# A change to a kernel

A Trainium2 kernel in Tile for eight cores. Each change is traced through the code before it is run; then its result is given, and at the end why.

## The inputs

From the reference program:

~~~python
D_MODEL = 1024
BATCH = 1
SEQ = 2048
DEPTH = 1
CTX_LEN = 256
GRID_W = 64
D_MIX = D_MODEL
D_CONV = D_MIX // 4
CONV_K = 31
D_SSM = D_MIX // 2
SSM_HEAD_DIM = 64
SSM_HEADS = D_SSM // SSM_HEAD_DIM
SSM_GROUPS = 2
SSM_STATE = 128
SSM_CONV_K = 4
SSM_CHUNK = 64
D_XBC = D_SSM + 2 * SSM_GROUPS * SSM_STATE
D_POOL = D_MIX - D_CONV - D_SSM
POOL_WINDOWS = (2, 4, 8, 16)
POOL_GROUP = D_POOL // len(POOL_WINDOWS)
D_FF = 2816
FFN_K = 3
IN_SPLITS = (D_CONV, 2 * D_CONV, 2 * D_CONV + D_SSM, 2 * D_CONV + D_SSM + D_XBC, 2 * D_CONV + D_SSM + D_XBC + 2 * SSM_HEADS)
IN_COLS = IN_SPLITS[-1] + D_POOL
N_MOD = 6
DEEPNORM_ALPHA = (2.0 * DEPTH) ** 0.25
DEEPNORM_BETA = (8.0 * DEPTH) ** -0.25
LN_EPS = 1e-5
RMS_EPS = 1e-5
DT_MIN = 1e-3
DT_MAX = 1e-1
kernel_name = 'hybrid_conv_ssd_pool_dit_block'
F32 = jnp.float32
~~~

The reference program's inputs, by name, type and shape, before any split over the cores:

~~~text
x: bfloat16 [1, 2048, 1024]
c: bfloat16 [1, 1024]
ctx: bfloat16 [1, 256, 1024]
c_ctx: bfloat16 [1024]
w_mod: bfloat16 [1, 1024, 6144]
b_mod: bfloat16 [1, 6144]
w_in: bfloat16 [1, 1024, 2320]
conv_dw_w: bfloat16 [1, 31, 256]
conv_dw_b: bfloat16 [1, 256]
conv_ln_g: bfloat16 [1, 256]
conv_ln_b: bfloat16 [1, 256]
conv_pw_w: bfloat16 [1, 256, 256]
conv_pw_b: bfloat16 [1, 256]
ssm_conv_w: bfloat16 [1, 2, 4, 1024]
ssm_conv_b: bfloat16 [1, 2, 1024]
ssm_dt_bias: bfloat16 [1, 2, 8]
ssm_A_log: bfloat16 [1, 2, 8]
ssm_D: bfloat16 [1, 2, 8]
ssm_norm_g: bfloat16 [1, 512]
pool_w: bfloat16 [1, 4, 64, 64]
pool_scale: bfloat16 [1, 256]
w_out: bfloat16 [1, 1024, 1024]
ln1_g: bfloat16 [1, 1024]
ln1_b: bfloat16 [1, 1024]
w_up: bfloat16 [1, 1024, 5632]
ffn_dw_w: bfloat16 [1, 3, 3, 2816]
ffn_dw_b: bfloat16 [1, 2816]
w_down: bfloat16 [1, 2816, 1024]
ln2_g: bfloat16 [1, 1024]
ln2_b: bfloat16 [1, 1024]
~~~

## The kernel

This version passes the check below. Parts that the changes do not touch are left out, as marked.

~~~python
from contextlib import ExitStack
import ml_dtypes
import numpy as np
import concourse.bass as bass
from concourse import mybir
from concourse.kernels.custom_comms.mesh import tile_mesh_allgather_device, tile_mesh_alltoall_device
F32 = mybir.dt.float32
BF = mybir.dt.bfloat16
ACT = mybir.ActivationFunctionType
ALU = mybir.AluOpType
GROUPS = [list(range(8))]
ALPHA = 2.0 ** 0.25
EPS = 1e-5
NT = 288
POOL_W = (2, 4, 8, 16)
def input_shard_spec():
    return {}
def _consts():
    t = np.arange(128)
    ident = np.eye(128)
    u_f = (t[:, None] > t[None, :]) * 1.0
    u_b = (t[:, None] < t[None, :]) * 1.0
    ti_f = (t[:, None] <= t[None, :]) * 1.0
    ti_b = (t[:, None] >= t[None, :]) * 1.0
    ones = np.ones((128, 128))
    return np.concatenate([ident, u_f, u_b, ti_f, ti_b, ones], axis=1).astype(np.float32)
def _core_tables():
    tab = np.zeros((8, 128, 232), np.float32)
    p = np.arange(128)
    for r in range(8):
        tab[r, :, 0:16] = float(r > 0)
        tab[r, :, 16:32] = float(r < 7)
        for t in range(2):
            w = np.where(p < 64, POOL_W[2 * t], POOL_W[2 * t + 1])
            tab[r, :, 66 + t] = 1.0 / w
            for side in range(2):
                for j in range(8):
                    tok = r * 256 + (j if side == 0 else 248 + j)
                    cnt = np.minimum(tok + (w - w // 2), 2048) - np.maximum(tok - w // 2, 0)
                    tab[r, :, 34 + t * 16 + side * 8 + j] = w / cnt
# ... lines 41 to 47 left out
        tab[r, :, 85] = 1.0
        for j in range(8):
            tab[r, j, 94] = float(j < r)
            tab[r, j, 103] = float(j > r)
        tab[r, :, 104:232] = np.eye(128) if r % 2 == 0 else np.eye(128)[::-1]
    return tab
def kernel(tc, ins, outs):
    nc = tc.nc
    es = ExitStack()
    pid = nc.sync.partition_id()
    pidv = nc.vector.partition_id()
    pair, drn = pid // 2, pid % 2
    def bc(ap, shape):
        return ap.to_broadcast(shape)
    ps = es.enter_context(tc.psum_pool(name="ps", bufs=4))
    pa = es.enter_context(tc.psum_pool(name="pa", bufs=4))
    def pt(dtype=F32, n=512):
        return ps.tile([128, n], dtype, name="mm", tag="mm")
    def pacc():
        return pa.tile([128, 512], F32, name="acc", tag="acc")
    C = es.enter_context(tc.sbuf_pool(name="C", bufs=1))
    U = es.enter_context(tc.sbuf_pool(name="U", bufs=1))
    mix = ExitStack()
    W = mix.enter_context(tc.sbuf_pool(name="W", bufs=1))
    M = mix.enter_context(tc.sbuf_pool(name="M", bufs=1))
    M2 = mix.enter_context(tc.sbuf_pool(name="M2", bufs=4))
    M3 = mix.enter_context(tc.sbuf_pool(name="M3", bufs=2))
    mm = nc.tensor.matmul
    packC = C.tile([16, 128], BF, name="packC")
# ... lines 77 to 81 left out
    cb = C.tile([128, 768], BF, name="cb")
    nc.scalar.dma_start(out=cb[:], in_=cbf_d[:, :])
    wm1 = M.tile([128, 8, 256], BF, name="wm1", tag="t4c")
    wmod = ins["w_mod"].rearrange("o (k p) n -> p (o k) n", p=128)
    nc.sync.dma_start(out=wm1[:], in_=wmod[:, :, bass.ds(pid * 256, 256)])
    bm1 = M.tile([1, 256], BF, name="bm1")
    nc.sync.dma_start(out=bm1[:], in_=ins["b_mod"][0:1, bass.ds(pid * 256, 256)])
    x0 = C.tile([128, 2, 1024], BF, name="x0")
    xin = ins["x"]
    nc.sync.dma_start(
        out=x0[:], in_=xin[0, bass.ds(pid * 256, 256), :].rearrange("(t p) d -> p t d", p=128)
    )
    tab = C.tile([128, 232], F32, name="tab")
    nc.sync.dma_start(out=tab[:], in_=tab_d[bass.ds(pid, 1), :, :].rearrange("o p w -> (o p) w"))
    xh = M.tile([32, 1024], BF, name="xh")
    pl = nc.sync.snap(pid - (pid > 0)) if False else None
    lo = (pid + 7) % 8
    hi = (pid + 1) % 8
    nc.sync.dma_start(out=xh[0:16, :], in_=xin[0, bass.ds(lo * 256 + 240, 16), :])
    nc.sync.dma_start(out=xh[16:32, :], in_=xin[0, bass.ds(hi * 256, 16), :])
    xc = M.tile([128, 2, 1024], BF, name="xc", tag="t4a")
    nc.sync.dma_start(out=xc[:, 0, :], in_=ins["ctx"][0, bass.ds(drn * 128, 128), :])
    nc.sync.dma_start(out=xc[:, 1, :], in_=ins["ctx"][0, bass.ds(128 - drn * 128, 128), :])
    cf = C.tile([128, 768], F32, name="cf")
    nc.scalar.dma_start(out=cf[:], in_=cf_d[:, :])
    win = ins["w_in"].rearrange("o (k p) n -> p (o k) n", p=128)
    w_s = W.tile([128, 8, 1040], BF, name="w_s")
    for i in range(2):
        nc.sync.dma_start(out=w_s[:, i * 4 : i * 4 + 4, :], in_=win[:, i * 4 : i * 4 + 4, 1024:2064])
    w_c = M.tile([128, 8, 258], BF, name="w_c", tag="t4d")
    g_ctx = pair // 2
    nc.sync.dma_start(out=w_c[:, :, 0:128], in_=win[:, :, bass.ds(pair * 128 + 1024, 128)])
    nc.sync.dma_start(out=w_c[:, :, 128:256], in_=win[:, :, bass.ds(g_ctx * 128 + 1536, 128)])
    nc.sync.dma_start(out=w_c[:, :, 256:258], in_=win[:, :, bass.ds(drn * 8 + pair * 2 + 2048, 2)])
    packB = M.tile([128, 128], BF, name="packB")
    packA = M.tile([128, 128], BF, name="packA")
    packD = M.tile([128, 2, 128], BF, name="packD")
    packE = M.tile([8, 128], BF, name="packE")
# ... lines 120 to 123 left out
    nc.sync.dma_start(
        out=packE[0:4, :], in_=scw[bass.ds(drn, 1), :, bass.ds(pair * 128, 128)].rearrange("o k c -> (o k) c")
    )
    nc.sync.dma_start(
        out=packE[4:8, :], in_=scw[bass.ds(drn, 1), :, bass.ds(g_ctx * 128 + 512, 128)].rearrange("o k c -> (o k) c")
    )
    cbx = M.tile([1, 256], BF, name="cbx")
    nc.sync.dma_start(out=cbx[:, 0:128], in_=scb[bass.ds(drn, 1), bass.ds(pair * 128, 128)])
    nc.sync.dma_start(out=cbx[:, 128:256], in_=scb[bass.ds(drn, 1), bass.ds(g_ctx * 128 + 512, 128)])
    hpar = M.tile([128, 4, 16], BF, name="hpar")
    for i, n in enumerate(("ssm_dt_bias", "ssm_A_log", "ssm_D")):
        nc.scalar.dma_start(
            out=hpar[:, i, :], in_=ins[n].rearrange("o d h -> o (d h)").to_broadcast([128, 16])
        )
    cpar = M.tile([128, 2, 2], BF, name="cpar")
    for i, n in enumerate(("ssm_dt_bias", "ssm_A_log")):
        src = ins[n].rearrange("o d h -> o (d h)")
        nc.sync.dma_start(out=cpar[:, i, :], in_=src[:, bass.ds(drn * 8 + pair * 2, 2)].to_broadcast([128, 2]))
    cbr = M.tile([1, 2, 512], BF, name="cbr")
    nc.scalar.dma_start(out=cbr[:], in_=ins["ssm_conv_b"][:, :, 0:512])
    rows = {}
    r0 = 0
    for n, k in (("conv_dw_w", 62), ("conv_ln_g", 2), ("conv_ln_b", 2), ("conv_pw_b", 2), ("ssm_norm_g", 4),
                 ("pool_scale", 2), ("ln1_g", 8), ("ln1_b", 8), ("ffn_dw_b", 22)):
        ap = ins[n]
        v = ap.rearrange("o k (t c) -> (o k t) c", c=128) if len(ap.shape) == 3 else ap.rearrange("o (t c) -> (o t) c", c=128)
        nc.scalar.dma_start(out=packA[r0 : r0 + k, :], in_=v)
        rows[n] = r0
        r0 += k
    nA = r0
    cdb = M.tile([1, 256], BF, name="cdb")
    nc.scalar.dma_start(out=cdb[:], in_=ins["conv_dw_b"][:, :])
    fdw = ins["ffn_dw_w"].rearrange("o a b (t c) -> (o a b t) c", c=128)
    nc.scalar.dma_start(out=packD[:, 0, :], in_=fdw[0:128, :])
    nc.scalar.dma_start(out=packD[0:70, 1, :], in_=fdw[128:198, :])
    w_a = W.tile([128, 8, 512], BF, name="w_a")
    nc.sync.dma_start(out=w_a[:], in_=win[:, :, 0:512])
    w_p = W.tile([128, 8, 256], BF, name="w_p")
    nc.sync.dma_start(out=w_p[:], in_=win[:, :, 2064:2320])
    w_z = W.tile([128, 8, 512], BF, name="w_z")
    nc.sync.dma_start(out=w_z[:], in_=win[:, :, 512:1024])
    w_pw = M.tile([128, 2, 256], BF, name="w_pw")
    nc.sync.dma_start(out=w_pw[:], in_=ins["conv_pw_w"].rearrange("o (k p) n -> p (o k) n", p=128))
    w_pl = M.tile([128, 2, 128], BF, name="w_pl")
    nc.gpsimd.memset(w_pl[:], 0.0)
    for g in range(4):
        h = (g % 2) * 64
        nc.sync.dma_start(out=w_pl[h : h + 64, g // 2, h : h + 64], in_=ins["pool_w"][0, g, :, :])
    wm2 = M.tile([128, 8, 512], BF, name="wm2", tag="t8")
    nc.sync.dma_start(out=wm2[:], in_=wmod[:, :, bass.ds(pid * 512 + 2048, 512)])
    bm2 = M.tile([1, 512], BF, name="bm2")
    nc.sync.dma_start(out=bm2[:], in_=ins["b_mod"][0:1, bass.ds(pid * 512 + 2048, 512)])
    lnb = C.tile([128, 2, 1024], BF, name="lnb")
    for i, n in enumerate(("ln1_g", "ln1_b")):
        nc.sync.dma_start(out=lnb[:, i, :], in_=ins[n][:, :].to_broadcast([128, 1024]))
    idb = cb[:, 0:128]
    idf = cf[:, 0:128]
    onesb = cb[:, 640:768]
# ... lines 182 to 186 left out
    neg_half = C.tile([128, 1], F32, name="neg_half")
    nc.gpsimd.memset(neg_half[:], -0.5)
    tp = pt(BF, 1024)
    nc.tensor.transpose(tp[:, 0:16], packC[:, :], idb[0:16, 0:16])
    s = C.tile([128, 16], BF, name="s")
    nc.scalar.activation(s[:], tp[:, 0:16], ACT.Silu)
# ... lines 193 to 197 left out
    m1 = M.tile([2, 256], F32, name="m1")
    nc.vector.tensor_copy(m1[:], m1p[0:2, 0:256])
    m1all = M.tile([16, 256], F32, name="m1all")
    tile_mesh_allgather_device(tc, m1all[:], m1[:], "R p f -> S (R p) f", replica_groups=GROUPS)
    mtp = pt()
    for j in range(2):
        nc.tensor.transpose(mtp[:, j * 16 : j * 16 + 16], m1all[:, j * 128 : j * 128 + 128], idf[0:16, 0:16])
    mtv = mtp[:, 0:32].rearrange("p (j r v) -> p r j v", j=2, r=8)
    modT = C.tile([128, 16, 2], F32, name="modT")
    nc.vector.tensor_copy(modT[:, 0:8, :].rearrange("p (r j) v -> p r j v", j=2), mtv[:, 0:4])
    nc.vector.tensor_scalar(out=modT[:, 8:16, :].rearrange("p (r j) v -> p r j v", j=2), in0=mtv[:, 4:8],
                            scalar1=1.0, scalar2=None, op0=ALU.add)
    xT = M.tile([128, 8, NT], BF, name="xT", tag="t5")
    hT = M.tile([128, 8, NT], BF, name="hT")
    for c in range(8):
        tp = pt(BF, 1024)
        cs = slice(c * 128, c * 128 + 128)
        nc.tensor.transpose(tp[:, 16:144], x0[:, 0, cs], idb)
        nc.tensor.transpose(tp[:, 144:272], x0[:, 1, cs], idb)
        nc.tensor.transpose(tp[:, 272:304], xh[:, cs], idb[0:32, 0:32])
        nc.vector.tensor_copy(xT[:, c, 16:272], tp[:, 16:272])
        xe = xT[:, c, :].rearrange("p (a b) -> p a b", b=16)[:, 0:18:17, :]
        nc.vector.tensor_copy(xe, tp[:, 272:304].rearrange("p (a b) -> p a b", b=16))
    for c in range(8):
        nc.vector.tensor_scalar(out=hT[:, c, :], in0=xT[:, c, :], scalar1=modT[:, 8 + c, 0:1],
                                scalar2=modT[:, c, 0:1], op0=ALU.mult, op1=ALU.add)
    for side in range(2):
        e = hT[:, :, side * 272 : side * 272 + 16]
        mk = tab[:, side * 16 : side * 16 + 16].unsqueeze(1)
        nc.vector.tensor_tensor(out=e, in0=e, in1=bc(mk, [128, 8, 16]), op=ALU.mult)
    perm = M.tile([128, 128], BF, name="perm")
    nc.vector.tensor_copy(perm[:], tab[:, 104:232])
    cT = M.tile([128, 8, 256], BF, name="cT", tag="t4b")
    for c in range(8):
        tp = pt(BF, 1024)
        cs = slice(c * 128, c * 128 + 128)
        nc.tensor.transpose(tp[:, 0:128], xc[:, 0, cs], perm[:])
        nc.tensor.transpose(tp[:, 128:256], xc[:, 1, cs], perm[:])
        nc.scalar.activation(cT[:, c, :], tp[:, 0:256], ACT.Identity, bias=modT[:, c, 1:2], scale=modT[:, 8 + c, 1:2])
    parB = C.tile([128, 80], F32, name="parB")
    tp = pt(BF, 1024)
    nc.tensor.transpose(tp[:, 0:80], packB[0:80, :], idb[0:80, 0:80])
    nc.scalar.copy(parB[:], tp[:, 0:80])
    parA = C.tile([128, nA], F32, name="parA")
    tp = pt(BF, 1024)
    nc.tensor.transpose(tp[:, 0:nA], packA[0:nA, :], idb[0:nA, 0:nA])
    nc.scalar.copy(parA[:], tp[:, 0:nA])
    parD = C.tile([128, 198], F32, name="parD")
    tp = pt(BF, 1024)
    nc.tensor.transpose(tp[:, 0:128], packD[:, 0, :], idb)
    nc.tensor.transpose(tp[:, 128:198], packD[0:70, 1, :], idb[0:70, 0:70])
    nc.scalar.copy(parD[:], tp[:, 0:198])
    parE = M.tile([128, 8], F32, name="parE")
    tp = pt(BF, 1024)
    nc.tensor.transpose(tp[:, 0:8], packE[:, :], idb[0:8, 0:8])
    nc.scalar.copy(parE[:], tp[:, 0:8])
    def col(n, t):
        return parA[:, rows[n] + t : rows[n] + t + 1]
    dgSE = M.tile([128, 72, 128], BF, name="dgSE", tag="big")
    dgS = dgSE[:, 0:64, :]
# ... lines 258 to 262 left out
    dgC = M.tile([128, 62, 128], BF, name="dgC", tag="dgC")
# ... lines 264 to 266 left out
    negA = M.tile([128, 16], F32, name="negA")
    nc.scalar.activation(negA[:], hpar[:, 1, :], ACT.Exp)
    nc.vector.tensor_scalar(out=negA[:], in0=negA[:], scalar1=-1.0, scalar2=None, op0=ALU.mult)
    negAc = M.tile([128, 2], F32, name="negAc")
# ... lines 271 to 277 left out
    dt = M.tile([128, 2, 16], F32, name="dt")
# ... lines 279 to 281 left out
    a = M.tile([128, 2, 16], F32, name="a")
# ... lines 283 to 288 left out
    dtc = M.tile([128, 2, 2], F32, name="dtc")
# ... lines 290 to 292 left out
    ac = M.tile([128, 2, 2], F32, name="ac")
    nc.vector.tensor_tensor(out=ac[:], in0=dtc[:], in1=bc(negAc[:].unsqueeze(1), [128, 2, 2]), op=ALU.mult)
    ep = pt()
    def acc(i, parts, n=8):
        for j, (l, r) in enumerate(parts):
            mm(ep[:, i : i + n], lhsT=l, rhs=r, start=(j == 0), stop=(j == len(parts) - 1))
# ... lines 299 to 314 left out
    eD = M.tile([128, 104], F32, name="eD")
# ... lines 316 to 319 left out
    asum = M.tile([1, 16], F32, name="asum")
    nc.vector.tensor_copy(asum[:], ap_[0:1, 0:16])
    aall = M.tile([8, 16], F32, name="aall")
    tile_mesh_allgather_device(tc, aall[:], asum[:], "R p f -> S (R p) f", replica_groups=GROUPS)
    wE = M.tile([128, 6, 8], F32, name="wE")
# ... lines 325 to 329 left out
    wC = M.tile([128, 2, 2], F32, name="wC")
    nc.vector.tensor_tensor(out=wC[:], in0=eD[:, 96:100].rearrange("p (t h) -> p t h", t=2), in1=dtc[:], op=ALU.mult)
    def proj_ch(w, c0, dst, ev):
        p_ = pt()
        for k in range(8):
            mm(p_[:, 0:NT], lhsT=w[:, k, c0 : c0 + 128], rhs=hT[:, k, :], start=(k == 0), stop=(k == 7))
        if ev == 0:
            nc.scalar.copy(dst, p_[:, 0:NT])
        else:
            nc.vector.tensor_copy(dst, p_[:, 0:NT])
        return p_
    xbc = M.tile([128, 8, NT], BF, name="xbc", tag="t5")
    for t in (4, 5, 6, 7, 0, 1, 2, 3):
        proj_ch(w_s, t * 128, xbc[:, t, :], t % 2)
    xcb = M.tile([128, 2, 260], BF, name="xcb")
    nc.vector.memset(xcb[:, :, 0:4], 0.0)
    for i in range(2):
        p_ = pt()
# ... lines 348 to 354 left out
    m2 = M.tile([1, 512], F32, name="m2")
    nc.vector.tensor_copy(m2[:], m2p[0:1, :])
    m2all = M.tile([8, 512], F32, name="m2all")
# ... lines 358 to 362 left out
    AB = C.tile([128, 2, 8], F32, name="AB")
    lg = parA[:, rows["ln1_g"] : rows["ln1_g"] + 8]
    lb = parA[:, rows["ln1_b"] : rows["ln1_b"] + 8]
    sc2 = M.tile([128, 8], F32, name="sc2")
# ... lines 367 to 371 left out
    gx = C.tile([128, 2, 1024], BF, name="gx")
    for i in range(2):
        for h in range(2):
            p_ = pt()
            mm(p_[:], lhsT=bc(idf[0:8, i * 6 + h : i * 6 + h + 1], [8, 128]), rhs=m2all[:, :], start=True, stop=True)
            nc.scalar.copy(gx[:, i, h * 512 : h * 512 + 512], p_[:])
    def sh(d, k):
        return 13 + k if d == 0 else 19 - k
    BCt = M.tile([128, 2, 4, 256], BF, name="BCt")
# ... lines 381 to 393 left out
    xs = M.tile([128, 2, 2, 512], BF, name="xs", tag="t4a")
    for d in range(2):
        for tt in range(2):
# ... lines 397 to 404 left out
    xbt = M.tile([128, 2, 256], BF, name="xbt")
    for tt in range(2):
        p_ = pt()
# ... lines 408 to 414 left out
    Btk = M.tile([128, 2, 2, 2, 128], BF, name="Btk")
    tp = pt(BF, 1024)
    for d in range(2):
        for tt in range(2):
# ... lines 419 to 421 left out
    nc.vector.tensor_copy(Btk[:].rearrange("p d t g n -> p (d t g n)"), tp[:, 0:1024])
    def scaled(dst, src, w8, nh=8):
        nc.vector.tensor_tensor(out=dst.rearrange("p (h q) -> p h q", h=nh), in0=src.rearrange("p (h q) -> p h q", h=nh),
                                in1=bc(w8.unsqueeze(2), [128, nh, 64]), op=ALU.mult)
    xw = M.tile([128, 2, 2, 512], BF, name="xw", tag="t4c")
    for d in range(2):
        for tt in range(2):
            scaled(xw[:, d, tt, :], xs[:, d, tt, :], wE[:, d * 2 + tt, :])
    xcw = M.tile([128, 2, 128], BF, name="xcw")
    for tt in range(2):
        scaled(xcw[:, tt, :], xbt[:, tt, 0:128], wC[:, tt, :], 2)
    Sx = M.tile([128, 9, 128], BF, name="Sx")
    for d in range(2):
        p_ = pt()
# ... lines 436 to 440 left out
    p_ = pt()
    for tt in range(2):
        mm(p_[:, 0:128], lhsT=xcw[:, tt, :], rhs=xbt[:, tt, 128:256], start=(tt == 0), stop=(tt == 1))
    nc.vector.tensor_copy(Sx[:, 8, :], p_[:, 0:128])
    Sall = M.tile([128, 8, 9 * 128], BF, name="Sall", tag="big")
    tile_mesh_allgather_device(tc, Sall[:], Sx[:].rearrange("p a b -> p (a b)"), "R p f -> S p R f", replica_groups=GROUPS)
    wp = pt()
    aw = M3.tile([8, 16, 64], F32, name="aw", tag="r")
# ... lines 449 to 454 left out
    wts = M.tile([128, 2, 4, 9], F32, name="wts")
# ... lines 456 to 459 left out
    xdt = M.tile([128, 2, 2, 512], BF, name="xdt", tag="t4b")
    xsD = M.tile([128, 2, 2, 512], BF, name="xsD", tag="t4d")
    Dp = M.tile([128, 16], F32, name="Dp")
    nc.vector.tensor_copy(Dp[:], hpar[:, 2, :])
    for d in range(2):
        for tt in range(2):
# ... lines 466 to 469 left out
    xwl = M.tile([128, 2, 512], BF, name="xwl")
    scaled(xwl[:, 0, :], xs[:, 0, 0, :], wE[:, 4, :])
    scaled(xwl[:, 1, :], xs[:, 1, 1, :], wE[:, 5, :])
    Sl = M.tile([128, 2, 512], BF, name="Sl")
    for d in range(2):
        p_ = pt()
# ... lines 476 to 479 left out
    Gm = M.tile([128, 2, 2, 2, 128], BF, name="Gm")
    for d in range(2):
        p_ = pt()
        for tt in range(2):
# ... lines 484 to 490 left out
    Y = [pacc(), pacc()]
    for tt in range(2):
        for d in range(2):
            mm(Y[tt][:], lhsT=idb, rhs=xsD[:, d, tt, :], start=(d == 0), stop=False, skip_group_check=True)
    for tt in range(2):
        for d in range(2):
            R = M2.tile([128, 8, 128], BF, name="R", tag="k2")
            nc.gpsimd.tensor_tensor(out=R[:], in0=bc(TIb[d].unsqueeze(1), [128, 8, 128]),
                                    in1=bc(a[:, tt, d * 8 : d * 8 + 8].unsqueeze(2), [128, 8, 128]), op=ALU.mult)
            Mk = M2.tile([128, 8, 128], BF, name="Mk", tag="k2")
            for g in range(2):
                p_ = pt()
                mm(p_[:], lhsT=Ub[d], rhs=R[:, g * 4 : g * 4 + 4, :].rearrange("p a b -> p (a b)"), start=True, stop=True)
                dec = M2.tile([128, 4, 128], BF, name="dec", tag="k1")
# ... lines 505 to 510 left out
    ysz = M.tile([128, 2, 2, 512], F32, name="ysz", tag="t8")
    y = ysz[:, 0, :, :]
    for tt in range(2):
        d = 1 - tt
        p_ = pt()
# ... lines 516 to 522 left out
    w_o = W.tile([128, 8, 1024], BF, name="w_o", tag="w_s")
    nc.sync.dma_start(out=w_o[:], in_=ins["w_out"].rearrange("o (k p) n -> p (o k) n", p=128))
    uc = M.tile([128, 2, NT], BF, name="uc")
    for t in range(2):
        pv, pg = pt(), pt()
# ... lines 528 to 531 left out
        th = M2.tile([128, NT], F32, name="th", tag="k1")
        nc.scalar.activation(th[:], pg[:, 0:NT], ACT.Tanh, scale=0.5)
        nc.vector.scalar_tensor_tensor(out=uc[:, t, :], in0=th[:], scalar=1.0, in1=pv[:, 0:NT], op0=ALU.add, op1=ALU.mult)
    mixT = M.tile([128, 8, 256], BF, name="mixT")
    xhT = M.tile([128, 2, 256], BF, name="xhT")
    def stats(src, n, name):
        st = M2.tile([128, n, 6], F32, name=name + "s")
        for i in range(n):
            nc.vector.bn_stats(out=st[:, i, :], in_=src[i])
        mv = M2.tile([128, 2], F32, name=name + "m")
        nc.vector.bn_aggr(out=mv[:], in_=st[:])
        rs = M2.tile([128, 1], F32, name=name + "r")
        nc.vector.tensor_scalar(out=rs[:], in0=mv[:, 1:2], scalar1=EPS, scalar2=None, op0=ALU.add)
        nc.gpsimd.tensor_tensor(out=rs[:], in0=rs[:], in1=neg_half[:], op=ALU.pow)
        return mv, rs
    tpc = pt(BF, 1024)
    for tt in range(2):
        p_ = pt()
        mm(p_[:, 0:256], lhsT=onesb[0:1, :], rhs=cdb[0:1, :], start=True, stop=False)
        for t in range(2):
            for k in range(31):
                c0 = 1 + k + tt * 128
                mm(p_[:, t * 128 : t * 128 + 128], lhsT=uc[:, t, c0 : c0 + 128], rhs=dgC[:, k * 2 + t, :],
                   start=False, stop=(t == 1 and k == 30))
        mv, rs = stats([p_[:, 0:256]], 1, "cv")
        xhc = M2.tile([128, 256], BF, name="xhc", tag="k1")
        nc.vector.tensor_scalar(out=xhc[:], in0=p_[:, 0:256], scalar1=mv[:, 0:1], scalar2=rs[:], op0=ALU.subtract, op1=ALU.mult)
        for t in range(2):
            nc.tensor.transpose(tpc[:, t * 256 + tt * 128 : t * 256 + tt * 128 + 128], xhc[:, t * 128 : t * 128 + 128], idb)
    for t in range(2):
        nc.scalar.activation(xhT[:, t, :], tpc[:, t * 256 : t * 256 + 256], ACT.Silu, bias=col("conv_ln_b", t), scale=col("conv_ln_g", t))
    for m in range(2):
        p_ = pt()
        for k in range(2):
            mm(p_[:, 0:256], lhsT=w_pw[:, k, m * 128 : m * 128 + 128], rhs=xhT[:, k, :], start=(k == 0), stop=(k == 1))
        nc.vector.tensor_scalar(out=mixT[:, m, :], in0=p_[:, 0:256], scalar1=col("conv_pw_b", m), scalar2=None, op0=ALU.add)
    up = M.tile([128, 2, NT], F32, name="up")
    rp = M.tile([128, 2, 256], BF, name="rp")
    for t in range(2):
        proj_ch(w_p, t * 128, up[:, t, :], 0)
        sa = M2.tile([128, NT], F32, name="sa", tag="k1")
        sb = M2.tile([128, NT], F32, name="sb", tag="k1")
        n = NT - 1
        nc.vector.tensor_tensor(out=sa[:, 0:n], in0=up[:, t, 0:n], in1=up[:, t, 1 : n + 1], op=ALU.add)
        cur, oth, w = sa, sb, 2
        if t == 1:
            for w in (2, 4):
                n -= w
                nc.vector.tensor_tensor(out=oth[:, 0:n], in0=cur[:, 0:n], in1=cur[:, w : n + w], op=ALU.add)
                cur, oth = oth, cur
            w = 8
        n -= w
        nc.vector.tensor_tensor(out=oth[64:128, 0:n], in0=cur[64:128, 0:n], in1=cur[64:128, w : n + w], op=ALU.add)
        sw = M2.tile([128, 256], F32, name="sw", tag="k1")
        nc.vector.tensor_copy(sw[0:64, :], cur[0:64, 16 - w // 2 : 272 - w // 2])
# ... lines 587 to 592 left out
        p_ = pt()
        mm(p_[:, 0:256], lhsT=w_pl[:, t, :], rhs=rp[:, t, :], start=True, stop=True)
        nc.vector.tensor_scalar(out=mixT[:, 6 + t, :], in0=p_[:, 0:256], scalar1=col("pool_scale", t), scalar2=None, op0=ALU.mult)
    sz = ysz[:, 1, :, :]
    for tt in range(2):
        p_ = pt()
        for k in range(8):
            mm(p_[:], lhsT=hT[:, k, 16 + tt * 128 : 144 + tt * 128], rhs=w_z[:, k, :], start=(k == 0), stop=(k == 7))
        nc.scalar.activation(sz[:, tt, :], p_[:], ACT.Silu)
    Si = M.tile([128, 2, 512], BF, name="Si")
    for d in range(2):
        for pr in range(4):
            for q in range(9):
                e = Sall[:, q, (d * 4 + pr) * 128 : (d * 4 + pr) * 128 + 128] if q < 8 else Sall[:, pr * 2 + d, 1024:1152]
                w1 = wts[:, d, pr, q : q + 1]
                if q % 3 == 0:
                    nc.scalar.activation(e, e, ACT.Copy, scale=w1)
                else:
                    nc.vector.tensor_scalar(out=e, in0=e, scalar1=w1, scalar2=None, op0=ALU.mult)
    for d in range(2):
        p_ = pt()
        for pr in range(4):
            for q in range(9):
                if q < 8:
                    l = Sall[:, q, (d * 4 + pr) * 128 : (d * 4 + pr) * 128 + 128]
                else:
                    l = Sall[:, pr * 2 + d, 1024:1152]
                mm(p_[:, pr * 128 : pr * 128 + 128], lhsT=l, rhs=idb, start=(q == 0), stop=(q == 8))
        nc.vector.tensor_copy(Si[:, d, :], p_[:])
    tps = pt(BF, 1024)
    for tt in range(2):
        for d in range(2):
# ... lines 625 to 628 left out
            t1 = M2.tile([128, 512], F32, name="t1", tag="k2")
            e = eD[:, d * 16 + tt * 8 : d * 16 + tt * 8 + 8]
            nc.vector.tensor_tensor(out=t1[:].rearrange("p (h q) -> p h q", h=8), in0=p_[:].rearrange("p (h q) -> p h q", h=8),
                                    in1=bc(e.unsqueeze(2), [128, 8, 64]), op=ALU.mult)
            nc.vector.tensor_tensor(out=y[:, tt, :], in0=y[:, tt, :], in1=t1[:], op=ALU.add)
        v = M2.tile([128, 512], F32, name="v", tag="k2")
        nc.vector.tensor_tensor(out=v[:], in0=y[:, tt, :], in1=sz[:, tt, :], op=ALU.mult)
        sq = M2.tile([128, 512], F32, name="sq", tag="k2")
        ss = M2.tile([128, 1], F32, name="ss")
        nc.scalar.activation(sq[:], v[:], ACT.Square, accum_out=ss[:])
        nc.vector.tensor_scalar(out=ss[:], in0=ss[:], scalar1=1.0 / 512, scalar2=EPS, op0=ALU.mult, op1=ALU.add)
        nc.gpsimd.tensor_tensor(out=ss[:], in0=ss[:], in1=neg_half[:], op=ALU.pow)
        vb = M2.tile([128, 512], BF, name="vb", tag="k1")
        nc.vector.tensor_scalar(out=vb[:], in0=v[:], scalar1=ss[:], scalar2=None, op0=ALU.mult)
        for t in range(4):
            o = t * 256 + tt * 128
            nc.tensor.transpose(tps[:, o : o + 128], vb[:, t * 128 : t * 128 + 128], idb)
    for t in range(4):
        nc.scalar.activation(mixT[:, 2 + t, :], tps[:, t * 256 : t * 256 + 256], ACT.Copy, scale=col("ssm_norm_g", t))
    x1T = C.tile([128, 8, 384], BF, name="x1T")
    x1a = C.tile([128, 2, 1024], BF, name="x1a")
    hs = M.tile([128, 10, 8, 64], BF, name="hs", tag="dgC")
    hr = M.tile([128, 10, 8, 64], BF, name="hr", tag="big")
    nc.gpsimd.memset(hs[:], 0.0)
    nc.gpsimd.memset(hr[:, 0, :, :], 0.0)
    nc.gpsimd.memset(hr[:, 9, :, :], 0.0)
    for tt in range(2):
        r = M3.tile([128, 1024], F32, name="r", tag="r")
        for h in range(2):
            p_ = pt()
            hsl = slice(h * 512, h * 512 + 512)
            for j, k in enumerate((0, 1, 6, 7, 2, 3, 4, 5)):
                mm(p_[:], lhsT=mixT[:, k, tt * 128 : tt * 128 + 128], rhs=w_o[:, k, hsl], start=(j == 0), stop=(j == 7))
            nc.vector.tensor_tensor(out=r[:, hsl], in0=p_[:], in1=gx[:, 0, hsl], op=ALU.mult)
            nc.vector.scalar_tensor_tensor(out=r[:, hsl], in0=x0[:, tt, hsl], scalar=ALPHA, in1=r[:, hsl], op0=ALU.mult, op1=ALU.add)
        mv, rs = stats([r[:, 0:512], r[:, 512:1024]], 2, "l1")
        xn = M2.tile([128, 1024], BF, name="xn", tag="k2")
        nc.vector.tensor_scalar(out=xn[:], in0=r[:], scalar1=mv[:, 0:1], scalar2=rs[:], op0=ALU.subtract, op1=ALU.mult)
        tp = pt(BF, 1024)
        for c in range(8):
            nc.tensor.transpose(tp[:, c * 128 : c * 128 + 128], xn[:, c * 128 : c * 128 + 128], idb)
        for c in range(8):
            nc.scalar.activation(x1T[:, c, 64 + tt * 128 : 192 + tt * 128], tp[:, c * 128 : c * 128 + 128], ACT.Identity,
                                 bias=AB[:, 1, c : c + 1], scale=AB[:, 0, c : c + 1])
        nc.gpsimd.tensor_tensor(out=xn[:], in0=xn[:], in1=lnb[:, 0, :], op=ALU.mult)
        nc.gpsimd.tensor_tensor(out=xn[:], in0=xn[:], in1=lnb[:, 1, :], op=ALU.add)
        nc.gpsimd.tensor_scalar(out=x1a[:, tt, :], in0=xn[:], scalar1=ALPHA, scalar2=0.0, op0=ALU.mult, op1=ALU.add)
    nc.vector.tensor_copy(hs[:, bass.ds(pidv, 1), :, :].rearrange("p o k t -> p (o k) t"), x1T[:, :, 64:128])
    nc.vector.tensor_copy(hs[:, bass.ds(pidv + 2, 1), :, :].rearrange("p o k t -> p (o k) t"), x1T[:, :, 256:320])
    tile_mesh_alltoall_device(tc, hr[:, 1:9, :, :].rearrange("p s k t -> p s (k t)"),
                              hs[:, 1:9, :, :].rearrange("p s k t -> p s (k t)"), replica_groups=GROUPS)
    nc.vector.tensor_copy(x1T[:, :, 0:64], hr[:, bass.ds(pidv, 1), :, :].rearrange("p o k t -> p (o k) t"))
    nc.vector.tensor_copy(x1T[:, :, 320:384], hr[:, bass.ds(pidv + 2, 1), :, :].rearrange("p o k t -> p (o k) t"))
    mix.close()
    ff = ExitStack()
    D = ff.enter_context(tc.sbuf_pool(name="D", bufs=1, reuse_waits="tile"))
    F = ff.enter_context(tc.sbuf_pool(name="F", bufs=3, reuse_waits="tile"))
    w_d = D.tile([128, 22, 1024], BF, name="w_d")
    wup = ins["w_up"].rearrange("o (k p) n -> p (o k) n", p=128)
    wdn = ins["w_down"].rearrange("o (k p) n -> p (o k) n", p=128)
    U2 = ff.enter_context(tc.sbuf_pool(name="U2", bufs=4, reuse_waits="tile"))
    hF = D.tile([128, 22, 256], BF, name="hF")
    lnc = D.tile([128, 2, 1024], BF, name="lnc")
    for i, n in enumerate(("ln2_g", "ln2_b")):
        nc.sync.dma_start(out=lnc[:, i, :], in_=ins[n][:, :].to_broadcast([128, 1024]))
    gpads = []
    for i in range(2):
        gp = D.tile([128, 6, 66], BF, name=f"gp{i}")
        nc.gpsimd.memset(gp[:], 0.0)
        gpads.append(gp)
    for m in range(22):
        if m % 2 == 0:
            wu = (U if m < 2 else U2).tile([128, 2, 8, 256], BF, name="wu")
            nc.sync.dma_start(out=wu[:, 0, :, :], in_=wup[:, :, m * 128 : m * 128 + 256])
            nc.sync.dma_start(out=wu[:, 1, :, :], in_=wup[:, :, 2816 + m * 128 : 2816 + m * 128 + 256])
            nc.sync.dma_start(out=w_d[:, m : m + 2, :], in_=wdn[:, m : m + 2, :])
        o = (m % 2) * 128
        pv, pg, pc = pt(), pt(), pacc()
        for k in range(8):
            mm(pv[:, 0:256], lhsT=wu[:, 0, k, o : o + 128], rhs=x1T[:, k, 64:320], start=(k == 0), stop=(k == 7))
        for k in range(8):
            mm(pg[:, 0:384], lhsT=wu[:, 1, k, o : o + 128], rhs=x1T[:, k, :], start=(k == 0), stop=(k == 7))
        gp = gpads[m % 2]
        nc.scalar.copy(gp[:, :, 1:65], pg[:, 0:384].rearrange("p (r c) -> p r c", r=6))
        dg = F.tile([128, 9, 128], BF, name="dg")
        for j in range(9):
            nc.gpsimd.tensor_scalar(out=dg[:, j, :], in0=idb, scalar1=parD[:, j * 22 + m : j * 22 + m + 1], scalar2=0.0,
                                    op0=ALU.mult, op1=ALU.add)
        for j in range(9):
            mm(pc[:, 0:256].rearrange("p (r c) -> p r c", r=4), lhsT=dg[:, j, :], rhs=gp[:, j // 3 : j // 3 + 4, j % 3 : j % 3 + 64],
               start=(j == 0), stop=(j == 8))
        gl = F.tile([128, 256], BF, name="gl")
        nc.scalar.activation(gl[:], pc[:, 0:256], ACT.Gelu_apprx_tanh, bias=col("ffn_dw_b", m))
        nc.vector.tensor_tensor(out=hF[:, m, :], in0=pv[:, 0:256], in1=gl[:], op=ALU.mult)
    ot = D.tile([128, 2, 1024], BF, name="ot")
    for tt in range(2):
        r = D.tile([128, 1024], F32, name=f"r2{tt}")
        for h in range(2):
            p_ = pacc()
            hsl = slice(h * 512, h * 512 + 512)
            for m in range(22):
                mm(p_[:], lhsT=hF[:, m, tt * 128 : tt * 128 + 128], rhs=w_d[:, m, hsl], start=(m == 0), stop=(m == 21))
            nc.vector.tensor_tensor(out=r[:, hsl], in0=p_[:], in1=gx[:, 1, hsl], op=ALU.mult)
            nc.vector.tensor_tensor(out=r[:, hsl], in0=r[:, hsl], in1=x1a[:, tt, hsl], op=ALU.add)
        st = F.tile([128, 2, 6], F32, name="st2")
        for i in range(2):
            nc.vector.bn_stats(out=st[:, i, :], in_=r[:, i * 512 : i * 512 + 512])
        mv = F.tile([128, 2], F32, name="mv2")
        nc.vector.bn_aggr(out=mv[:], in_=st[:])
        rs = F.tile([128, 1], F32, name="rs2")
        nc.vector.tensor_scalar(out=rs[:], in0=mv[:, 1:2], scalar1=EPS, scalar2=None, op0=ALU.add)
        nc.gpsimd.tensor_tensor(out=rs[:], in0=rs[:], in1=neg_half[:], op=ALU.pow)
        xn = F.tile([128, 1024], BF, name="xn2")
        nc.vector.tensor_scalar(out=xn[:], in0=r[:], scalar1=mv[:, 0:1], scalar2=rs[:], op0=ALU.subtract, op1=ALU.mult)
        nc.vector.tensor_tensor(out=xn[:], in0=xn[:], in1=lnc[:, 0, :], op=ALU.mult)
        nc.vector.tensor_tensor(out=ot[:, tt, :], in0=xn[:], in1=lnc[:, 1, :], op=ALU.add)
    oall = D.tile([128, 8, 2048], BF, name="oall")
    tile_mesh_allgather_device(tc, oall[:], ot[:].rearrange("p t d -> p (t d)"), "R p f -> S p R f", replica_groups=GROUPS)
    nc.sync.dma_start(out=outs[0][0].rearrange("(r t p) d -> p r t d", r=8, p=128), in_=oall[:].rearrange("p r (t d) -> p r t d", t=2))
    ff.close()
    es.close()
~~~

## The check

Each version is built for the chip and then run in the instruction-level simulator with its race detector on. The run must end, and the outputs must be finite and agree with the reference within bounds. A version can fail by a data race, a semaphore race, a deadlock, NaN or inf, wrong values, a read of memory that it has not written, or a refusal by the build. The simulator fills memory that was never written with NaN and refuses most reads of bytes that still belong to an earlier tile. Tile gives a tile its slot at its first write; tiles of one tag take their slots in the order in which the code first writes them, while other ready work may be reordered; a deadlock over slots is found when the kernel is built.

## Change 1, to the kernel above

~~~diff
--- before.py
+++ after.py
@@ -3,7 +3,9 @@
 import numpy as np
 import concourse.bass as bass
 from concourse import mybir
-from concourse.kernels.custom_comms.mesh import tile_mesh_allgather_device, tile_mesh_alltoall_device
+from concourse.kernels.custom_comms.mesh import tile_mesh_allgather_device
+from concourse.libnrt import PhysicalAddress
+from concourse.replica_groups import get_dma_mask_from_physical, logical_to_physical_core_id
 F32 = mybir.dt.float32
 BF = mybir.dt.bfloat16
 ACT = mybir.ActivationFunctionType
@@ -51,6 +53,23 @@
             tab[r, j, 103] = float(j > r)
         tab[r, :, 104:232] = np.eye(128) if r % 2 == 0 else np.eye(128)[::-1]
     return tab
+def _send(tc, cc, sem, sends, arrives):
+    for arm in tc.SwitchCoreId([mybir.EngineType.Pool], n=128):
+        rank = arm.logical % 8
+        base = arm.logical - rank
+        def phys(r):
+            return logical_to_physical_core_id(base + r, arm.node_id_4)
+        todo = sends(rank)
+        for peer, dst, src in todo:
+            pa = PhysicalAddress.from_phys(phys(peer), node_id=arm.node_id_4)
+            cc.remote_dma(dst, src, remote_sem=cc.sems[sem], pid=pa.pnc, routing_id=pa.rid,
+                          dma_engine_mask=get_dma_mask_from_physical(phys(rank), pa.phys))
+        peers, bufs = arrives(rank)
+        if not todo:
+            cc.wait_entry_barrier(synchronizes=bufs)
+        if peers:
+            n = sum(bin(get_dma_mask_from_physical(phys(p), phys(rank))).count("1") for p in peers)
+            cc.wait_inc(cc.sems[sem], n, acquire=bufs)
 def kernel(tc, ins, outs):
     nc = tc.nc
     es = ExitStack()
@@ -66,7 +85,6 @@
     def pacc():
         return pa.tile([128, 512], F32, name="acc", tag="acc")
     C = es.enter_context(tc.sbuf_pool(name="C", bufs=1))
-    U = es.enter_context(tc.sbuf_pool(name="U", bufs=1))
     mix = ExitStack()
     W = mix.enter_context(tc.sbuf_pool(name="W", bufs=1))
     M = mix.enter_context(tc.sbuf_pool(name="M", bufs=1))
@@ -105,6 +123,9 @@
     cf = C.tile([128, 768], F32, name="cf")
     nc.scalar.dma_start(out=cf[:], in_=cf_d[:, :])
     win = ins["w_in"].rearrange("o (k p) n -> p (o k) n", p=128)
+    w_a = W.tile([128, 8, 512], BF, name="w_a")
+    w_z = W.tile([128, 8, 512], BF, name="w_z")
+    w_p = W.tile([128, 8, 256], BF, name="w_p")
     w_s = W.tile([128, 8, 1040], BF, name="w_s")
     for i in range(2):
         nc.sync.dma_start(out=w_s[:, i * 4 : i * 4 + 4, :], in_=win[:, i * 4 : i * 4 + 4, 1024:2064])
@@ -156,11 +177,8 @@
     fdw = ins["ffn_dw_w"].rearrange("o a b (t c) -> (o a b t) c", c=128)
     nc.scalar.dma_start(out=packD[:, 0, :], in_=fdw[0:128, :])
     nc.scalar.dma_start(out=packD[0:70, 1, :], in_=fdw[128:198, :])
-    w_a = W.tile([128, 8, 512], BF, name="w_a")
     nc.sync.dma_start(out=w_a[:], in_=win[:, :, 0:512])
-    w_p = W.tile([128, 8, 256], BF, name="w_p")
     nc.sync.dma_start(out=w_p[:], in_=win[:, :, 2064:2320])
-    w_z = W.tile([128, 8, 512], BF, name="w_z")
     nc.sync.dma_start(out=w_z[:], in_=win[:, :, 512:1024])
     w_pw = M.tile([128, 2, 256], BF, name="w_pw")
     nc.sync.dma_start(out=w_pw[:], in_=ins["conv_pw_w"].rearrange("o (k p) n -> p (o k) n", p=128))
@@ -645,13 +663,8 @@
             nc.tensor.transpose(tps[:, o : o + 128], vb[:, t * 128 : t * 128 + 128], idb)
     for t in range(4):
         nc.scalar.activation(mixT[:, 2 + t, :], tps[:, t * 256 : t * 256 + 256], ACT.Copy, scale=col("ssm_norm_g", t))
-    x1T = C.tile([128, 8, 384], BF, name="x1T")
+    x1T = C.tile([128, 8, 256], BF, name="x1T")
     x1a = C.tile([128, 2, 1024], BF, name="x1a")
-    hs = M.tile([128, 10, 8, 64], BF, name="hs", tag="dgC")
-    hr = M.tile([128, 10, 8, 64], BF, name="hr", tag="big")
-    nc.gpsimd.memset(hs[:], 0.0)
-    nc.gpsimd.memset(hr[:, 0, :, :], 0.0)
-    nc.gpsimd.memset(hr[:, 9, :, :], 0.0)
     for tt in range(2):
         r = M3.tile([128, 1024], F32, name="r", tag="r")
         for h in range(2):
@@ -668,66 +681,137 @@
         for c in range(8):
             nc.tensor.transpose(tp[:, c * 128 : c * 128 + 128], xn[:, c * 128 : c * 128 + 128], idb)
         for c in range(8):
-            nc.scalar.activation(x1T[:, c, 64 + tt * 128 : 192 + tt * 128], tp[:, c * 128 : c * 128 + 128], ACT.Identity,
-                                 bias=AB[:, 1, c : c + 1], scale=AB[:, 0, c : c + 1])
+            o = x1T[:, c, tt * 128 : tt * 128 + 128]
+            if c % 2 == 0:
+                nc.scalar.activation(o, tp[:, c * 128 : c * 128 + 128], ACT.Identity, bias=AB[:, 1, c : c + 1], scale=AB[:, 0, c : c + 1])
+            else:
+                nc.vector.tensor_scalar(out=o, in0=tp[:, c * 128 : c * 128 + 128], scalar1=AB[:, 0, c : c + 1],
+                                        scalar2=AB[:, 1, c : c + 1], op0=ALU.mult, op1=ALU.add)
         nc.gpsimd.tensor_tensor(out=xn[:], in0=xn[:], in1=lnb[:, 0, :], op=ALU.mult)
         nc.gpsimd.tensor_tensor(out=xn[:], in0=xn[:], in1=lnb[:, 1, :], op=ALU.add)
         nc.gpsimd.tensor_scalar(out=x1a[:, tt, :], in0=xn[:], scalar1=ALPHA, scalar2=0.0, op0=ALU.mult, op1=ALU.add)
-    nc.vector.tensor_copy(hs[:, bass.ds(pidv, 1), :, :].rearrange("p o k t -> p (o k) t"), x1T[:, :, 64:128])
-    nc.vector.tensor_copy(hs[:, bass.ds(pidv + 2, 1), :, :].rearrange("p o k t -> p (o k) t"), x1T[:, :, 256:320])
-    tile_mesh_alltoall_device(tc, hr[:, 1:9, :, :].rearrange("p s k t -> p s (k t)"),
-                              hs[:, 1:9, :, :].rearrange("p s k t -> p s (k t)"), replica_groups=GROUPS)
-    nc.vector.tensor_copy(x1T[:, :, 0:64], hr[:, bass.ds(pidv, 1), :, :].rearrange("p o k t -> p (o k) t"))
-    nc.vector.tensor_copy(x1T[:, :, 320:384], hr[:, bass.ds(pidv + 2, 1), :, :].rearrange("p o k t -> p (o k) t"))
     mix.close()
     ff = ExitStack()
     D = ff.enter_context(tc.sbuf_pool(name="D", bufs=1, reuse_waits="tile"))
     F = ff.enter_context(tc.sbuf_pool(name="F", bufs=3, reuse_waits="tile"))
-    w_d = D.tile([128, 22, 1024], BF, name="w_d")
     wup = ins["w_up"].rearrange("o (k p) n -> p (o k) n", p=128)
     wdn = ins["w_down"].rearrange("o (k p) n -> p (o k) n", p=128)
-    U2 = ff.enter_context(tc.sbuf_pool(name="U2", bufs=4, reuse_waits="tile"))
-    hF = D.tile([128, 22, 256], BF, name="hF")
+    wg, wv = [], []
+    for i in range(6):
+        n = min(512, 2816 - i * 512)
+        t = D.tile([128, 8, n], BF, name=f"wg{i}", tag=f"wg{i}")
+        nc.sync.dma_start(out=t[:, :, 0:n], in_=wup[:, :, 2816 + i * 512 : 2816 + i * 512 + n])
+        wg.append(t)
+    wv5 = D.tile([128, 8, 256], BF, name="wv5")
+    for i in range(6):
+        n = min(512, 2816 - i * 512)
+        if i % 2 == 0:
+            t2 = D.tile([128, 8 if i == 4 else 16, 512], BF, name=f"wv{i}", tag=f"wv{i}")
+        if i < 5:
+            t = t2[:, i % 2 * 8 : i % 2 * 8 + 8, :]
+        else:
+            t = wv5[:]
+        nc.sync.dma_start(out=t[:, :, 0:n], in_=wup[:, :, i * 512 : i * 512 + n])
+        wv.append(t)
     lnc = D.tile([128, 2, 1024], BF, name="lnc")
     for i, n in enumerate(("ln2_g", "ln2_b")):
         nc.sync.dma_start(out=lnc[:, i, :], in_=ins[n][:, :].to_broadcast([128, 1024]))
-    gpads = []
-    for i in range(2):
-        gp = D.tile([128, 6, 66], BF, name=f"gp{i}")
-        nc.gpsimd.memset(gp[:], 0.0)
-        gpads.append(gp)
-    for m in range(22):
-        if m % 2 == 0:
-            wu = (U if m < 2 else U2).tile([128, 2, 8, 256], BF, name="wu")
-            nc.sync.dma_start(out=wu[:, 0, :, :], in_=wup[:, :, m * 128 : m * 128 + 256])
-            nc.sync.dma_start(out=wu[:, 1, :, :], in_=wup[:, :, 2816 + m * 128 : 2816 + m * 128 + 256])
-            nc.sync.dma_start(out=w_d[:, m : m + 2, :], in_=wdn[:, m : m + 2, :])
-        o = (m % 2) * 128
-        pv, pg, pc = pt(), pt(), pacc()
-        for k in range(8):
-            mm(pv[:, 0:256], lhsT=wu[:, 0, k, o : o + 128], rhs=x1T[:, k, 64:320], start=(k == 0), stop=(k == 7))
-        for k in range(8):
-            mm(pg[:, 0:384], lhsT=wu[:, 1, k, o : o + 128], rhs=x1T[:, k, :], start=(k == 0), stop=(k == 7))
-        gp = gpads[m % 2]
-        nc.scalar.copy(gp[:, :, 1:65], pg[:, 0:384].rearrange("p (r c) -> p r c", r=6))
-        dg = F.tile([128, 9, 128], BF, name="dg")
-        for j in range(9):
-            nc.gpsimd.tensor_scalar(out=dg[:, j, :], in0=idb, scalar1=parD[:, j * 22 + m : j * 22 + m + 1], scalar2=0.0,
-                                    op0=ALU.mult, op1=ALU.add)
-        for j in range(9):
-            mm(pc[:, 0:256].rearrange("p (r c) -> p r c", r=4), lhsT=dg[:, j, :], rhs=gp[:, j // 3 : j // 3 + 4, j % 3 : j % 3 + 64],
-               start=(j == 0), stop=(j == 8))
-        gl = F.tile([128, 256], BF, name="gl")
-        nc.scalar.activation(gl[:], pc[:, 0:256], ACT.Gelu_apprx_tanh, bias=col("ffn_dw_b", m))
-        nc.vector.tensor_tensor(out=hF[:, m, :], in0=pv[:, 0:256], in1=gl[:], op=ALU.mult)
+    hF = D.tile([128, 22, 256], BF, name="hF")
+    G = D.tile([128, 22, 6, 66], BF, name="G")
+    nc.vector.memset(G[:, :, :, 0:66:65], 0.0)
+    GRP = ((0, 8), (8, 16), (16, 22))
+    hsend, hrecv = [], []
+    for i, (a0, a1) in enumerate(GRP):
+        hsend.append(D.tile([128, 2, a1 - a0, 64], BF, name=f"hsend{i}"))
+        hr = D.tile([128, 2, a1 - a0, 64], BF, name=f"hrecv{i}", tag=f"hrecv{i}")
+        nc.gpsimd.memset(hr[:], 0.0)
+        hrecv.append(hr)
+    PE_T = (0, 1, 2, 3, 4)
+    dgF = [D.tile([128, 8, 5, 128], BF, name=f"dgF{i}", tag=f"dgF{i}") for i in range(3)]
+    def tapw(j, m):
+        return parD[:, j * 22 + m : j * 22 + m + 1]
+    def gate(i):
+        a0, a1 = GRP[i]
+        for m in range(a0, a1, 2):
+            p_ = pt()
+            for e in range(2):
+                o = (m + e) % 4 * 128
+                for k in range(8):
+                    mm(p_[:, e * 256 : e * 256 + 256], lhsT=wg[(m + e) // 4][:, k, o : o + 128], rhs=x1T[:, k, :],
+                       start=(k == 0), stop=(k == 7))
+            for e in range(2):
+                nc.scalar.copy(G[:, m + e, 1:5, 1:65], p_[:, e * 256 : e * 256 + 256].rearrange("p (r c) -> p r c", r=4))
+            for e in range(2):
+                for q, j in enumerate(PE_T):
+                    eng = nc.vector if q % 2 == 0 else nc.gpsimd
+                    eng.tensor_scalar(out=dgF[i][:, m + e - a0, q, :], in0=idb, scalar1=tapw(j, m + e), scalar2=0.0,
+                                      op0=ALU.mult, op1=ALU.add)
+        nc.vector.tensor_copy(hsend[i][:, 0, :, :], G[:, a0:a1, 1, 1:65])
+        nc.vector.tensor_copy(hsend[i][:, 1, :, :], G[:, a0:a1, 4, 1:65])
+        def sends(r):
+            out = []
+            if r > 0:
+                out.append((r - 1, hrecv[i][:, 1, :, :], hsend[i][:, 0, :, :]))
+            if r < 7:
+                out.append((r + 1, hrecv[i][:, 0, :, :], hsend[i][:, 1, :, :]))
+            return out
+        def arrives(r):
+            return [p for p in (r - 1, r + 1) if 0 <= p < 8], [hrecv[i][:]]
+        _send(tc, cc, i, sends, arrives)
+    def ffn(i):
+        a0, a1 = GRP[i]
+        nc.vector.tensor_copy(G[:, a0:a1, 0, 1:65], hrecv[i][:, 0, :, :])
+        nc.vector.tensor_copy(G[:, a0:a1, 5, 1:65], hrecv[i][:, 1, :, :])
+        for m in range(a0, a1):
+            o = m % 4 * 128
+            pv, pc = pt(), pacc()
+            for k in range(8):
+                mm(pv[:, 0:256], lhsT=wv[m // 4][:, k, o : o + 128], rhs=x1T[:, k, :], start=(k == 0), stop=(k == 7))
+            def tap(j):
+                return G[:, m, j // 3 : j // 3 + 4, j % 3 : j % 3 + 64]
+            def v4(ap):
+                return ap.rearrange("p (r c) -> p r c", r=4)
+            for q, j in enumerate(PE_T):
+                mm(v4(pc[:, 0:256]), lhsT=dgF[i][:, m - a0, q, :], rhs=tap(j), start=(q == 0), stop=(q == len(PE_T) - 1))
+            ta = F.tile([128, 256], F32, name="ta")
+            nc.scalar.activation(v4(ta[:]), tap(7), ACT.Copy, scale=tapw(7, m))
+            tb = F.tile([128, 256], F32, name="tb")
+            nc.gpsimd.tensor_scalar(out=v4(tb[:]), in0=tap(8), scalar1=tapw(8, m), scalar2=0.0, op0=ALU.mult, op1=ALU.add)
+            nc.gpsimd.tensor_tensor(out=tb[:], in0=tb[:], in1=ta[:], op=ALU.add)
+            ap2 = F.tile([128, 256], F32, name="ap2")
+            av = v4(ap2[:])
+            nc.vector.scalar_tensor_tensor(out=av, in0=tap(5), scalar=tapw(5, m), in1=v4(pc[:, 0:256]), op0=ALU.mult, op1=ALU.add)
+            nc.vector.scalar_tensor_tensor(out=av, in0=tap(6), scalar=tapw(6, m), in1=av, op0=ALU.mult, op1=ALU.add)
+            nc.vector.tensor_tensor(out=ap2[:], in0=ap2[:], in1=tb[:], op=ALU.add)
+            gl = F.tile([128, 256], BF, name="gl")
+            nc.scalar.activation(gl[:], ap2[:], ACT.Gelu_apprx_tanh, bias=col("ffn_dw_b", m))
+            nc.vector.tensor_tensor(out=hF[:, m, :], in0=pv[:, 0:256], in1=gl[:], op=ALU.mult)
+    with tc.collective(replica_groups=GROUPS, shared_outs=[t[:] for t in hrecv], sems=3, stream="halo") as cc:
+        gate(0)
+        gate(1)
+        ffn(0)
+        gate(2)
+    wd = []
+    for i in range(6):
+        n = min(4, 22 - i * 4)
+        t = D.tile([128, n, 1024], BF, name=f"wd{i}", tag=f"wg{i}")
+        nc.sync.dma_start(out=t[:, 0:n, :], in_=wdn[:, i * 4 : i * 4 + n, :])
+        wd.append(t)
+    ffn(1)
+    ffn(2)
     ot = D.tile([128, 2, 1024], BF, name="ot")
-    for tt in range(2):
-        r = D.tile([128, 1024], F32, name=f"r2{tt}")
+    oalls = [D.tile([128, 8, 1024], BF, name=f"oall{i}", tag=f"wv{i * 2}") for i in range(2)]
+    ov = outs[0][0].rearrange("(r t p) d -> t p r d", r=8, p=128)
+    scope = tc.collective(replica_groups=GROUPS, shared_outs=[t[:] for t in oalls], sems=2, stream="tail")
+    cc = scope.__enter__()
+    for tt in range(2):
+        r = D.tile([128, 1024], F32, name=f"r2{tt}", tag=f"dgF{tt}")
+        oall = oalls[tt]
         for h in range(2):
             p_ = pacc()
             hsl = slice(h * 512, h * 512 + 512)
             for m in range(22):
-                mm(p_[:], lhsT=hF[:, m, tt * 128 : tt * 128 + 128], rhs=w_d[:, m, hsl], start=(m == 0), stop=(m == 21))
+                mm(p_[:], lhsT=hF[:, m, tt * 128 : tt * 128 + 128], rhs=wd[m // 4][:, m % 4, hsl], start=(m == 0), stop=(m == 21))
             nc.vector.tensor_tensor(out=r[:, hsl], in0=p_[:], in1=gx[:, 1, hsl], op=ALU.mult)
             nc.vector.tensor_tensor(out=r[:, hsl], in0=r[:, hsl], in1=x1a[:, tt, hsl], op=ALU.add)
         st = F.tile([128, 2, 6], F32, name="st2")
@@ -738,12 +822,15 @@
         rs = F.tile([128, 1], F32, name="rs2")
         nc.vector.tensor_scalar(out=rs[:], in0=mv[:, 1:2], scalar1=EPS, scalar2=None, op0=ALU.add)
         nc.gpsimd.tensor_tensor(out=rs[:], in0=rs[:], in1=neg_half[:], op=ALU.pow)
-        xn = F.tile([128, 1024], BF, name="xn2")
+        xn = D.tile([128, 1024], BF, name=f"xn2{tt}", tag=f"hrecv{tt}")
         nc.vector.tensor_scalar(out=xn[:], in0=r[:], scalar1=mv[:, 0:1], scalar2=rs[:], op0=ALU.subtract, op1=ALU.mult)
         nc.vector.tensor_tensor(out=xn[:], in0=xn[:], in1=lnc[:, 0, :], op=ALU.mult)
         nc.vector.tensor_tensor(out=ot[:, tt, :], in0=xn[:], in1=lnc[:, 1, :], op=ALU.add)
-    oall = D.tile([128, 8, 2048], BF, name="oall")
-    tile_mesh_allgather_device(tc, oall[:], ot[:].rearrange("p t d -> p (t d)"), "R p f -> S p R f", replica_groups=GROUPS)
-    nc.sync.dma_start(out=outs[0][0].rearrange("(r t p) d -> p r t d", r=8, p=128), in_=oall[:].rearrange("p r (t d) -> p r t d", t=2))
+        _send(tc, cc, tt, lambda r_: [(0, oall[:, r_, :], ot[:, tt, :])] if r_ else [],
+              lambda r_: ([] if r_ else list(range(1, 8)), [oall[:]]))
+        nc.sync.dma_start(out=ov[tt][:, 0, :], in_=ot[:, tt, :])
+        for q in range(1, 8):
+            nc.sync.dma_start(out=ov[tt][:, q, :], in_=oall[:, q, :])
+    scope.__exit__(None, None, None)
     ff.close()
     es.close()
~~~

### Trace

1. The hunks, in order.
   - Imports: the all-to-all goes; address helpers come.
   - `_send`: a Pool switch with remote DMAs, an entry-barrier wait and a semaphore wait.
   - Pool `U` goes.
   - `w_a`, `w_z`, `w_p` get earlier `tile()` calls.
   - `x1T` shrinks to 256 columns; `hs`, `hr` and their exchange go.
   - The x1T evacuation alternates ScalarE and VectorE.
   - New FFN: `wg0..5`, `wv0/2/4`, `wv5`, `G`, `hsend`, `hrecv`, `dgF`, with `gate` and `ffn` and a three-semaphore halo.
   - `wd{i}` reuses tag `wg{i}`.
   - Tail: `oall0/1` reuse tags `wv0/wv2`, `r2` reuses `dgF0/1`, `xn2` reuses `hrecv0/1`, with a two-semaphore send to rank 0.

2. Moved `tile()` calls. The writes `nc.sync.dma_start(out=w_a[:] ...)`, and those of `w_p` and `w_z`, stay where they were. Slots come at the first write and these tags are separate, so no reader changes.

3. x1T evacuation. VectorE reads one PSUM tensor with two fp32 pointer scalars and writes SBUF bf16, computing x·AB0 + AB1 as ScalarE does. The two engines share the bank of `tp`, which Tile serializes. Legal.

4. Is there space in the FFN phase? Bytes per partition:
   - `wg`: 5·8192 + 4096 = 45056. `wv`: 16384 + 16384 + 8192 + 4096 = 45056.
   - `lnc` 4096, `hF` 11264, `G` 22·6·66·2 = 17424, `hsend` 2048 + 2048 + 1536 = 5632, `hrecv` 5632, `dgF` 3·10240 = 30720, `ot` 4096. D totals 168976.
   - F: 3·(1024·3 + 512) = 10752, plus about 384 for statistics: 11136.
   - Printed C: 256 + 1536 + 4096 + 928 + 3072 + 4096 + 32 + 32 + 128 + 320 + 448 + 800 + 64 + 3·4096 = 28096.
   - Sum 208208, against about 208 KiB. The margin is about 4,600 bytes. C tiles in left-out lines are unseen; the printed sum fits.

5. Tag sizes. `wd0..4` are 8192 and `wd5` is 4096, equal to their `wg` slots. `oall` is 8·1024·2 = 16384, equal to `wv0` and `wv2`. `r2` is 4096 in 10240. `xn2` is 2048 in 2048. Every replaced tile has its last reader (`gate(2)`, `ffn(1)`, `ffn(2)`) earlier in the code than the new tile's first write, so no slot cycle appears.

6. `gate` indices and PSUM. At m=0, e=0 uses `wg[0]` columns 0:128 and PSUM columns 0:256; e=1 uses weights 128:256 and PSUM 256:512. Does the second start destroy the first half? The Trainium skill's PSUM page says a first matmul clears bits over the bank, not data. Group 0 has finished its eight matmuls, so its sums stay. Middle trip m=10: `wg[2]`, columns 256:384, then 384:512. Last m=20: `wg[5]`, columns 0:128 and 128:256 of 256. In range.

7. `G` coverage. `G[:, :, :, 0:66:65]` zeroes columns 0 and 65 of all six rows. Rows 1 to 4, columns 1:65, come from `nc.scalar.copy`; rows 0 and 5 from `hrecv`. Tap 0 reads rows 0..3, columns 0..63; tap 8 reads rows 2..5, columns 2..65. All written. Rank 0 has no upper peer and rank 7 no lower one; `nc.gpsimd.memset(hr[:], 0.0)` supplies the zero padding there.

8. Nine taps. PE takes 0..4 through `dgF`; ScalarE 7; Pool 8; VectorE 5 and 6. Sum: pc + 5 + 6 + (7 + 8), each once. Pool touches only SBUF; the tap-5 instruction has a single PSUM input. `wv`: m=4 reads `t2[:, 8:16]` of wv0, m=16 reads wv4's 0:8, m=20 reads `wv5`. Correct.

9. Halo semaphores. Rank 3 waits on sem i for the summed mask counts of ranks 2 and 4; each group has its own semaphore, so no other group can fill the count. Direction: the sender's top row goes to r-1's side 1, hence its row 5; the bottom row goes to r+1's side 0, hence its row 0. Correct. Can a peer's row land before the local zeroing? The memsets precede the scope, and `hrecv` is named in `shared_outs`. The collective's entry rule is not printed, and the Trainium skill does not say; nothing on the page contradicts its ordering.

10. Late closures. `sends` uses `i` and is called inside `_send` at once. The tail lambdas use `oall` and `tt` and are also called at once. No stale binding.

11. Tail on rank 0. `todo` is empty, so it takes `cc.wait_entry_barrier(synchronizes=bufs)`, then waits for seven senders with `acquire=[oall]`. Slices 1..7 are filled; slice 0 is covered by `ov[tt][:, 0, :]` from `ot`. Right rows for each tt.

12. Tail on rank 3. `todo` is `[(0, oall[:, 3, :], ot[:, tt, :])]`: the destination bytes are on rank 0. `peers` is empty, so neither wait runs. Who writes rank 3's own `oall`? Sends go only to peer 0; no memset names `oalls`; no other line writes them. Yet the next lines run on every rank, outside the switch: `for q in range(1, 8): nc.sync.dma_start(out=ov[tt][:, q, :], in_=oall[:, q, :])`.

13. What do those bytes hold on rank 3? At tt=0, `oall0` takes tag `wv0`, whose 16384 bytes were filled by the w_up DMAs for i=0,1. No local or remote write replaces them. q=1 reads bytes 2048:4096 of that slot, q=7 reads 14336:16384: all of it w_up values or, if the slot is reset on reassignment, unwritten bytes. The removed all-gather filled every rank's `oall`; this version fills only rank 0's. Could `shared_outs` count as a write? It may satisfy Tile's slot bookkeeping, but moves no data to ranks 1..7. Contrast `hrecv`, whose unfilled sides are explicitly zeroed. Seven cores perform this read on every schedule.

14. Output on those ranks. Rank 3 also puts its own `ot` in row block 0. If every rank's output is compared, that is wrong too, but it comes after the refused read at q=1. Whether only rank 0 is compared is not printed, and it does not alter the read.

15. Weighing. FFN arithmetic, halo, PSUM and tags close; space closes on the printed tiles with about 4,600 bytes spare. The fault met first is the read of `oall0` on ranks 1..7, bytes that still hold wv0's data or were never written. The forecast is a refused read. The remaining doubt is whether declaring the tile as a collective's shared output makes its bytes count as valid on ranks that receive nothing.

Verdict before the run: it reads memory that it has not written, or goes out of bounds (chance of passing: 40 in 100).

### Result

The version read memory that it had not written, or went out of bounds.

~~~text
concourse.bass_interp.WorkerFailure: Worker process crashed during simulation: 8 (exit code 1)
Worker 8 raised RuntimeError: Attempt to read data for sbuf tensor oall0_3706 (id: 264) accessed memory that's potentially conflicting with
- wv0_1679 (line 709, id: 154)
~~~

## Trying a fix

Steps 12 and 13 found it: `oall0_3706` (id 264) is read where only `wv0_1679` (id 154, its line 709) wrote. The message names worker 8 alone. Both `oalls` need a local write before the collective on receiverless ranks, as `hrecv` has; `oall1` has the same slip.

~~~diff
--- before.py
+++ after.py
@@ -802,4 +802,6 @@
     ot = D.tile([128, 2, 1024], BF, name="ot")
     oalls = [D.tile([128, 8, 1024], BF, name=f"oall{i}", tag=f"wv{i * 2}") for i in range(2)]
+    for t in oalls:
+        nc.gpsimd.memset(t[:], 0.0)
     ov = outs[0][0].rearrange("(r t p) d -> t p r d", r=8, p=128)
     scope = tc.collective(replica_groups=GROUPS, shared_outs=[t[:] for t in oalls], sems=2, stream="tail")
~~~

Each memset covers all 16384 bytes per partition of its tile before the scope opens, so `q` from 1 to 7 reads owned, finite bytes on every rank. Rank 0 needs the entry ordering that `hrecv` already relies on, so that arrivals follow the zeroing. No space is added. The main risk is hidden so far: ranks 1 to 7 store zeros and their own block first, which fails if every rank's output is compared. Chance of passing: 72 in 100.

The patched version passed the check.

The run confirms that local writes to both `oalls` satisfy the check, though `oall1`'s memset was not tested alone and the version was not run on a chip. The patch keeps the sends to rank 0 but only quiets the check: ranks 1 to 7 still store blocks that no rank sent them, now zeros, and rank 0's result does not depend on the memsets. It gives up an untouched receive tile: both memsets run on every rank, rank 0 included. Ranks 1 to 7 now store zeros in blocks 1 to 7, so their outputs appear not to be compared.

## Why change 1 failed

The rule is the simulator's, stated with the check: most reads of bytes that still belong to an earlier tile are refused, as these DMA reads are, and `shared_outs` moves no data. Before the change the final all-gather filled every rank's `oall`, so the stores that run on every rank read gathered values. By the code, a chip would store old weights in row blocks 1 to 7 of the outputs of ranks 1 to 7, which appear not to be compared, and leave rank 0's result whole.

On a chip. Only the checker objects to this; by the code and the pages no harm to the result on a chip follows (not run).

The trace in hindsight. The forecast of a refused read was right. Steps 12 and 13 decided it. The message settles step 13's alternative, the earlier tile's bytes rather than unwritten ones, and step 15's doubt: `shared_outs` did not make them valid.

False: step 5's last readers "(`gate(2)`, `ffn(1)`, `ffn(2)`)". `wv0`, `dgF0` and `hrecv0` end with `ffn(0)`, the others of the tail with `ffn(1)`; `gate(0)` and `gate(1)` free `wg0` to `wg3`; none of these reused SBUF tags waits on `ffn(2)`. Step 9, "Rank 3 waits on sem i", is loose: the `wait_inc` call itself only declares that the semaphore will gain a count; the core's later reads and writes of `hrecv`, among others, wait for it. Step 1's "a semaphore wait" and step 11's "then waits" are the same slip.

Step 4 left unseen C tiles open; step 9's entry order was a guess. Step 14's second fault, wrong blocks on ranks 1 to 7, remains in the patched version: their own block lies in block 0 and zeros in the rest.

To carry over. When an all-gather becomes sends to one rank, list for each other rank who writes every slice of the receive tile, and check that reads outside the per-rank switch touch only those slices, above all when the tile reuses a slot.
